# A change to a kernel

A Trainium2 kernel in raw Bass. Each change is traced through the code before it is run; then its result is given, and at the end why.

## The inputs

From the reference program:

~~~python
D_MODEL = 1024
BATCH = 1
SEQ = 512
DEPTH = 2
GRID_W = 64
ROPE_THETA = 10000.0
ATTN_HEADS = 8
ATTN_KV_HEADS = 2
ATTN_HEAD_DIM = 64
ATTN_WIDTH = ATTN_HEADS * ATTN_HEAD_DIM
KV_WIDTH = ATTN_KV_HEADS * ATTN_HEAD_DIM
Q_BLOCK = 128
CONV_CH = D_MODEL - ATTN_WIDTH
CONV_WIDTH = 31
CONV_PAD = CONV_WIDTH // 2
L0_IN = ATTN_WIDTH + 2 * KV_WIDTH + 2 * CONV_CH
RET_HEADS = 4
RET_KEY_DIM = D_MODEL // RET_HEADS
RET_VAL_DIM = 2 * RET_KEY_DIM
RET_QK_WIDTH = RET_HEADS * RET_KEY_DIM
RET_V_WIDTH = RET_HEADS * RET_VAL_DIM
L1_IN = 2 * RET_QK_WIDTH + 2 * RET_V_WIDTH
RET_CHUNK = 128
FFN_HIDDEN = -(-8 * D_MODEL // (3 * 256)) * 256
DEEPNORM_ALPHA = (2 * DEPTH) ** 0.25
DEEPNORM_BETA = (8 * DEPTH) ** -0.25
LN_EPS = 1e-5
RMS_EPS = 1e-6
kernel_name = 'hybrid_attn_conv_retention_encoder'
_drawn_inputs = setup_inputs
def setup_inputs(seed: int = 0) -> dict:
    key = jax.random.key(seed)
    ks = iter(jax.random.split(key, 40))
    def normal(shape, scale):
        return jax.random.normal(next(ks), shape, jnp.float32) * scale
    def gain(n):
        return 1.0 + normal((n,), 0.02)
    base_decay = jnp.asarray(np.log(1.0 - 2.0 ** (-5.0 - np.arange(RET_HEADS))), jnp.float32)
    d = D_MODEL
    inp = {}
    inp['x'] = normal((BATCH, SEQ, d), 1.0)
    inp['l0_w_in'] = normal((d, L0_IN), d ** -0.5)
    inp['l0_q_norm_g'] = gain(ATTN_HEAD_DIM)
    inp['l0_k_norm_g'] = gain(ATTN_HEAD_DIM)
    inp['l0_dw_w'] = normal((CONV_WIDTH, CONV_CH), CONV_WIDTH ** -0.5)
    inp['l0_dw_b'] = normal((CONV_CH,), 0.02)
    inp['l0_conv_norm_g'] = gain(CONV_CH)
    inp['l0_conv_norm_b'] = normal((CONV_CH,), 0.02)
    inp['l0_w_out'] = normal((ATTN_WIDTH + CONV_CH, d), (ATTN_WIDTH + CONV_CH) ** -0.5 * DEEPNORM_BETA)
    inp['l0_ln_mix_g'] = gain(d)
    inp['l0_ln_mix_b'] = normal((d,), 0.02)
    inp['l0_ffn_w_gate'] = normal((d, FFN_HIDDEN), d ** -0.5)
    inp['l0_ffn_w_up'] = normal((d, FFN_HIDDEN), d ** -0.5)
    inp['l0_ffn_w_down'] = normal((FFN_HIDDEN, d), FFN_HIDDEN ** -0.5 * DEEPNORM_BETA)
    inp['l0_ln_ffn_g'] = gain(d)
    inp['l0_ln_ffn_b'] = normal((d,), 0.02)
    inp['l1_w_in'] = normal((d, L1_IN), d ** -0.5)
    inp['l1_log_decay_fwd'] = base_decay * (1.0 + normal((RET_HEADS,), 0.05))
    inp['l1_log_decay_bwd'] = base_decay * (1.0 + normal((RET_HEADS,), 0.05))
    inp['l1_ret_norm_g'] = gain(RET_V_WIDTH)
    inp['l1_w_out'] = normal((RET_V_WIDTH, d), RET_V_WIDTH ** -0.5 * DEEPNORM_BETA)
    inp['l1_ln_mix_g'] = gain(d)
    inp['l1_ln_mix_b'] = normal((d,), 0.02)
    inp['l1_ffn_w_gate'] = normal((d, FFN_HIDDEN), d ** -0.5)
    inp['l1_ffn_w_up'] = normal((d, FFN_HIDDEN), d ** -0.5)
    inp['l1_ffn_w_down'] = normal((FFN_HIDDEN, d), FFN_HIDDEN ** -0.5 * DEEPNORM_BETA)
    inp['l1_ln_ffn_g'] = gain(d)
    inp['l1_ln_ffn_b'] = normal((d,), 0.02)
    return inp
def setup_inputs(seed=0):
    import zlib
    import numpy as np
    out = dict(_drawn_inputs(seed))
    spreads = {}
    factors = {'l0_q_norm_g': 8.0,
     'l0_k_norm_g': 8.0,
     'l0_dw_b': 8.0,
     'l0_conv_norm_g': 8.0,
     'l0_conv_norm_b': 8.0,
     'l1_ret_norm_g': 23.91,
     'l1_ln_mix_g': 2.69,
     'l1_ln_mix_b': 2.761,
     'l1_ln_ffn_g': 7.813,
     'l1_ln_ffn_b': 8.713}
    for name, (base, spread) in spreads.items():
        noise = np.random.default_rng([zlib.crc32(name.encode()), seed]).standard_normal(out[name].shape)
        drawn = base * np.exp(spread * noise) if base else spread * noise
        out[name] = __import__('jax').numpy.asarray(drawn.astype(out[name].dtype))
    for name, factor in factors.items():
        out[name] = (out[name] * factor).astype(out[name].dtype)
    return out
~~~

## The kernel

This version passes the check below. Parts that the changes do not touch are left out, as marked.

~~~python
from contextlib import ExitStack
import numpy as np
import concourse.bass as bass
from concourse import mybir
ALU = mybir.AluOpType
ACT = mybir.ActivationFunctionType
AX = mybir.AxisListType
F32 = mybir.dt.float32
F32R = mybir.dt.float32r
P = 128
SEQ = 512
D = 1024
TT = SEQ // P
KD = D // P
N = 512
HIDDEN = 2816
NH = HIDDEN // P
# ... lines 18 to 32 left out
C_DOWN0 = C_FFN0 + NH
C_RET = C_DOWN0 + NH // 2
C_OUT1 = C_RET + 6 * RH
C_FFN1 = C_OUT1 + 8
C_DOWN1 = C_FFN1 + NH
N_CHUNKS = C_DOWN1 + NH // 2
SEAMS = (C_OUT0, C_FFN0, C_RET, C_FFN1)
SIDE_A, SIDE_B = (0, 1, 4, 5), (2, 3, 6, 7)
# ... lines 41 to 54 left out
TAPS_AT[17] = TAPS_AT[19] = 2
ON_PE = [(2, k) for k in range(PE_TAPS)] + [(3, k) for k in range(TAPS)]
assert sum(TAPS_AT.values()) == len(ON_PE)
# ... lines 58 to 65 stand in the diff
    ctx = ExitStack()
    with ctx:
        top = [-(-nc.sbuf_base // 32) * 32]
# ... lines 69 to 109 left out
        KB = 1024
        h32 = place("h32", [P, NH, SEQ], F32, work)
# ... lines 112 to 118 left out
        gate32 = place("gate32", [P, 2, SEQ], F32, tmp_at)
        up32 = place("up32", [P, 2, SEQ], F32, tmp_at + 4 * KB)
# ... lines 121 to 181 left out
        hi_made = sem("hi_made")
        lo_made = sem("lo_made")
        seam_lo_made = sem("seam_lo_made")
        chunk_used = sem("chunk_used")
# ... lines 186 to 195 left out
        x_normed = sem("x_normed")
        resid_read = sem("resid_read")
        gate_made = sem("gate_made")
        h_made = sem("h_made")
# ... lines 200 to 207 left out
        mix_lo_made = sem("mix_lo_made")
# ... lines 209 to 277 left out
        g_read = sem("g_read")
        y_made = sem("y_made")
        y_turned = sem("y_turned")
# ... lines 281 to 292 stand in the diff
        W1, WO1 = by_row_tile(ins["l1_w_in"]), by_row_tile(ins["l1_w_out"])
        gate_w = [by_row_tile(ins[f"l{i}_ffn_w_gate"]) for i in range(2)]
        up_w = [by_row_tile(ins[f"l{i}_ffn_w_up"]) for i in range(2)]
        down_w = [by_row_tile(ins[f"l{i}_ffn_w_down"]) for i in range(2)]
        A0 = HEADS * HD + 2 * KV * HD
        class Chunk:
            def __init__(self, first, turn=0, stride=2):
                self.s = first % 2
                self.first = first
                self.c = first + stride * turn
                self.nth = first // 2 + stride // 2 * turn
                self.lo = self.c + 1 - 2 * sum(first >= seam for seam in SEAMS)
        def wait_split(eng, c):
# ... lines 306 to 309 left out
            eng.wait_ge(lo_made, Chunk(c).lo)
        def load(eng, ch, src, looped=False):
            if looped:
                eng.wait_ge(lo_made, ch.lo - 2)
            elif ch.first >= 2:
                wait_split(eng, ch.first - 2)
# ... lines 316 to 318 left out
        def make_hi(act, ch):
            act.wait_ge(raw_landed[ch.s], 16 * ch.nth + 16)
            if ch.first >= 2:
                act.wait_ge(chunk_used, ch.c - 1)
            act.activation(w_hi[ch.s][:], raw[ch.s][:], ACT.Copy).then_inc(hi_made, 1)
        def make_lo(eng, ch, made=lo_made):
            eng.wait_ge(hi_made, ch.c + 1)
            eng.tensor_tensor(w_lo[ch.s][:], raw[ch.s][:], f32(w_hi[ch.s][:]), ALU.subtract)\
               .then_inc(made, 1)
        def turn_bank(stage, t, half):
            return t + 4 * half if stage else (2, 6, 0, 4)[t] + half
# ... lines 330 to 336 stand in the diff
        block = ctx.enter_context(nc.Block())
        @block.sync
        def _(sp):
# ... lines 340 to 363 left out
            def ffn_loads(layer, c_ffn, c_down):
                for i in range(2):
                    for k, w in enumerate((gate_w[layer], up_w[layer])):
                        load(sp, Chunk(c_ffn + 2 * i + k), w[:, :, i * 256:i * 256 + 256])
                with sp.Fori(2, NH // 2) as i:
                    load(sp, Chunk(c_ffn, i), gate_w[layer][:, :, bass.ds(i * 256, 256)], looped=True)
                    load(sp, Chunk(c_ffn + 1, i), up_w[layer][:, :, bass.ds(i * 256, 256)], looped=True)
                for j in range(NH // 2):
                    if j == 2:
                        sp.wait_ge(x_normed, 8 * (2 * layer + 1))
# ... lines 374 to 380 left out
            sp.wait_ge(x_normed, 8 * 2)
# ... lines 382 to 396 left out
            for t in range(TT):
                for half in range(2):
                    sp.wait_ge(x_normed, 8 * 3 + 2 * t + half + 1)
# ... lines 400 to 403 left out
        def _(pool):
            own = [0]
            def mine(instruction):
                own[0] += 1
                instruction.then_inc(pool_own, 1)
                pool.wait_ge(pool_own, own[0])
# ... lines 410 to 417 left out
            for x in range(2):
                for out_half, (a, b) in enumerate(((0, 1), (1, 0))):
                    for in_half, table in enumerate((a, b)):
                        dims = slice(HD // 2 * in_half, HD // 2 * (in_half + 1))
                        nc.gpsimd.tensor_tensor(rope_gain[:, :, x, out_half, dims], rope0[:, :, table, :],
                                                qk_gain[:, x, dims].unsqueeze(1).broadcast_to([P, TT, HD // 2]), ALU.mult)\
                            .then_inc(rope_gain_made, 1)
            for t in range(TT):
# ... lines 426 to 428 left out
                for copy in range(2):
                    nc.gpsimd.tensor_tensor(k_roped[:, t, :, copy, :], k_turned[:, t, :].rearrange("p (h d) -> p h d", d=HD),
                                            k_rstd[:, t, :].unsqueeze(2).broadcast_to([P, KV, HD]), ALU.mult)\
# ... lines 432 to 459 left out
            def seam(d, c):
                norm_rstd(d, 0)
                norm_rstd(d, 1)
                make_lo(pool, Chunk(c), seam_lo_made)
                norm_rstd(d, 2)
                make_lo(pool, Chunk(c + 1), seam_lo_made)
                norm_rstd(d, 3)
            def fourth_sums(layer, c_ffn):
                def fourth_sum(i, up):
# ... lines 469 to 475 stand in the diff
            fourth_sums(0, C_FFN0)
            seam(1, C_RET)
            pool.wait_ge(x_normed, 8 * 2)
# ... lines 479 to 482 left out
            base = own[0]
            with pool.Fori(0, RH) as h:
                pool.wait_ge(ret_masked, 4 * h + FREE)
                nc.gpsimd.tensor_tensor(mask[:], ahead[:], decay[:, 0, bass.ds(h, 1)].broadcast_to([P, SPAN]), ALU.mult)\
                    .then_inc(pool_own, 1)
                nc.gpsimd.tensor_tensor(mask_b[:], behind[:], decay[:, 1, bass.ds(h, 1)].broadcast_to([P, SPAN]), ALU.mult)\
# ... lines 489 to 495 left out
            own[0] = base + 2 * RH
# ... lines 497 to 501 left out
        def _(act):
# ... lines 503 to 510 left out
            make_hi(act, Chunk(C_KV))
            for t in range(TT):
                xT_tile_hi(0, t)
            make_hi(act, Chunk(C_GLU[0]))
# ... lines 515 to 527 left out
            def glu_sigmoid(ct):
# ... lines 529 to 531 left out
                else:
                    act.wait_ge(chunk_used, C_GLU[p] + 1)
# ... lines 534 to 536 left out
            def query_square(t):
                act.wait_ge(part_made, PM_Q + t + 1) if t < TT - 1 else act.wait_ge(chunk_used, C_Q + 2)
# ... lines 539 to 545 left out
            for t in range(TT):
                act.wait_ge(part_made, PM_KV + t + 1) if t < TT - 1 else act.wait_ge(chunk_used, C_KV + 1)
# ... lines 548 to 550 left out
            make_hi(act, Chunk(C_GLU[0] + 1))
            glu_sigmoid(0)
            glu_sigmoid(1)
            make_hi(act, Chunk(C_Q))
# ... lines 555 to 578 left out
            def attention_step(s):
# ... lines 580 to 604 left out
                if s + 1 in OUT0_SPLIT_STEPS:
                    make_hi(act, Chunk(C_OUT0 + OUT0_SPLIT_STEPS.index(s + 1)))
# ... lines 607 to 636 left out
            def seam(d, c):
                variance(d, 0)
                variance(d, 1)
                make_hi(act, Chunk(c))
# ... lines 641 to 643 left out
                make_hi(act, Chunk(c + 1))
# ... lines 645 to 654 left out
            def swiglu(layer, c_ffn, c_down, pm):
                h0 = NH * layer
                def plain_gate(i, m):
                    if m == 0:
                        act.wait_ge(part_made, pm + 2 * i + 1)
                    else:
                        act.wait_ge(chunk_used, c_ffn + 2 * i + 1)
                    if i:
                        act.wait_ge(h_made, h0 + 2 * i + m - 1)
                    nc.scalar.activation(gate32[:, m, :], ps[:, m, :], ACT.Silu).then_inc(gate_made, 1)
# ... lines 665 to 678 stand in the diff
                    nc.scalar.activation(piece(ch, j, w_hi, sum_hi[(ch.first - c_ffn) % 2][:]),
                                         piece(ch, j, raw, w_sum[:].rearrange("p j k n -> p j (k n)")), ACT.Copy)\
                        .then_inc(piece_hi_made, 1)
                    if j == PIECES - 1:
                        act.sem_inc(hi_made, 1)
                def product_copy(i, up, n):
                    act.wait_ge(product_made, 3 * n + 1)
                    act.wait_ge(h_made, h0 + 2 * i)
                    nc.scalar.activation((gate32, up32)[up][:, 0, 0:256], ps[:, BANKS_OF[up][0], 0:256], ACT.Copy)\
                        .then_inc(product_copied, 1)
                def fast_gate(i, n):
                    act.wait_ge(tile_added, ADDS * n + ADDS)
                    nc.scalar.activation(gate32[:], gate32[:], ACT.Silu).then_inc(gate_made, 2)
                def rows_hi(j):
                    act.wait_ge(h_made, h0 + 2 * j + 2)
                    if j < 4:
                        act.wait_ge(chunk_used, c_down - 1 + (j > 0))
# ... lines 696 to 706 stand in the diff
                    if last:
                        product_copy(i, 1, n + 1)
                        make_hi(act, Chunk(c_down))
                        rows_hi(0)
                        fast_gate(i, n)
                    else:
                        piece_hi(later, n + 2, 0)
# ... lines 714 to 733 stand in the diff
                rows_hi(1)
                for j in range(2, NH // 2):
                    make_hi(act, Chunk(c_down + j))
                    rows_hi(j)
            for j in range(2):
                make_hi(act, Chunk(C_OUT0 + 2 + j))
            seam(0, C_FFN0)
            swiglu(0, C_FFN0, C_DOWN0, PM_FFN0)
            act.sem_inc(g_read, FREE)
# ... lines 743 to 746 left out
            def head(h, between=lambda: None):
                make_hi(act, Chunk(C_RET + 2, h, 6))
                for x, dst in ((0, rq_hi), (1, rk_hi)):
# ... lines 750 to 752 left out
                    if x == 0:
                        make_hi(act, Chunk(C_RET + 3, h, 6))
                act.wait_ge(exponent_made, h + 1)
                nc.scalar.activation(mask[:], mask[:], ACT.Exp).then_inc(mask_made, 1)
                make_hi(act, Chunk(C_RET + 4, h, 6))
                for t in range(TT):
                    if t < TT - 1:
                        act.wait_ge(part_made, PM_RET + 8 * h + 2 + t + 1)
                    else:
                        act.wait_ge(chunk_used, C_RET + 6 * h + 4)
                    nc.scalar.activation(rv_hi[:, t, :], ps[:, SIDE_B[t], :], ACT.Copy).then_inc(rv_hi_made, 1)
                make_hi(act, Chunk(C_RET + 5, h, 6))
# ... lines 765 to 769 left out
                make_hi(act, Chunk(C_RET + 6, h, 6))
                between()
                for t in range(TT):
                    if t < TT - 1:
                        act.wait_ge(part_made, PM_RET + 8 * h + 5 + t + 1)
                    else:
                        act.wait_ge(chunk_used, C_RET + 6 * h + 6)
# ... lines 777 to 780 left out
                    nc.scalar.activation(tmp[2 + t % 2][:], ps[:, SIDE_A[t], :], ACT.Silu).then_inc(g_read, 1)
            with act.Fori(0, RH - 1) as h:
                head(h)
                make_hi(act, Chunk(C_RET + 7, h, 6))
            head(RH - 1, lambda: [y_tile_hi(q) for q in range(4)])
            make_hi(act, Chunk(C_OUT1 + 1))
            for q in range(4, RH * TT):
                y_tile_hi(q)
                if q in (7, 11, 15):
                    make_hi(act, Chunk(C_OUT1 + (q + 1) // 4))
            for j in range(5, 8):
                make_hi(act, Chunk(C_OUT1 + j))
            seam(2, C_FFN1)
            swiglu(1, C_FFN1, C_DOWN1, PM_FFN1)
# ... lines 795 to 797 left out
        def _(dve):
            class Own:
                n, per_turn, turn = 0, 0, 0
                def value(self):
                    return self.n + self.per_turn * self.turn if self.per_turn else self.n
            own = Own()
            def mine(instruction, wait=True):
                instruction.then_inc(dve_own, 1)
                own.n += 1
                if wait:
                    dve.wait_ge(dve_own, own.value())
# ... lines 809 to 818 left out
            def conv(count):
                for ct, k in taps[tapped[0]:tapped[0] + count]:
                    if k == 0:
                        dve.wait_ge(par_landed, 16 * 6)
                        dve.wait_ge(z_made, ct + 1)
                        nc.vector.tensor_scalar(acc[:, ct, :], zpad[:, ct, k:k + SEQ], conv_par[:, ct, k:k + 1],
                                                conv_par[:, ct, TAPS:TAPS + 1], ALU.mult, ALU.add).then_inc(tap_done, 1)
                    else:
# ... lines 827 to 829 left out
                        nc.vector.scalar_tensor_tensor(acc[:, ct, :], zpad[:, ct, k:k + SEQ], conv_par[:, ct, k:k + 1],
                                                       acc[:, ct, :], ALU.mult, ALU.add).then_inc(tap_done, 1)
# ... lines 832 to 836 left out
            def glu_product(ct):
# ... lines 838 to 841 left out
                else:
                    dve.wait_ge(chunk_used, C_GLU[p] + 2)
                nc.vector.tensor_tensor(zpad[:, ct, PAD:PAD + SEQ], tmp[3 - m][:], ps[:, VALUE_BANKS[m], :],
                                        ALU.mult).then_inc(z_made, 1)
# ... lines 846 to 850 left out
            def rope_tile(t, x, bank, heads, out, made):
                src = ps[:, bank, 0:heads * HD].rearrange("p (h d) -> p h d", d=HD)
                turned_halves = []
                for half in range(2):
                    dst = tmp[half][:, 0:heads * HD].rearrange("p (h d) -> p h d", d=HD)
                    mine(nc.vector.tensor_tensor(dst, src, rope_gain[:, t, x, half, :].unsqueeze(1).broadcast_to([P, heads, HD]),
                                                 ALU.mult), wait=half == 1)
# ... lines 858 to 881 left out
            for g in range(KV):
                dve.wait_ge(k_hi_made, g + 1)
                nc.vector.scalar_tensor_tensor(k_lo[:, g, :], ps[:, K_BANKS[g], :], -1.0, f32(k_hi[:, g, :]),
                                               ALU.mult, ALU.subtract).then_inc(k_lo_made, 1)
# ... lines 886 to 944 left out
            def pair_scaled(p):
                dve.wait_ge(head_done, 2 * p + 2)
                dve.wait_ge(inv_copied, p + 1)
                nc.vector.tensor_tensor(o_pair[:], o_pair[:], ps[:, OUT_BANKS[p % 2], :], ALU.mult).then_inc(o_scaled, 1)
# ... lines 949 to 952 left out
            def variance(t, halves, made, eps):
                for i, x in enumerate(halves):
                    mine(nc.vector.bn_stats(stats[:, t, i, :], x), wait=(i == len(halves) - 1))
                if own.per_turn:
                    dve.sem_inc(stats_seen, 1)
# ... lines 958 to 962 left out
            def conv_normalised(t):
                dve.wait_ge(conv_rstd, t + 1)
                nc.vector.tensor_scalar(conv_norm[:, t, :], ps[:, SCORE_BANKS[t % 2], :], moments[:, t, 0:1], rstd[:, t:t + 1],
                                        ALU.subtract, ALU.mult).then_inc(conv_normed, 1)
# ... lines 967 to 982 left out
            for j in range(2):
                make_lo(dve, Chunk(C_OUT0 + 2 + j))
            def add_residual(t, half, made=None):
                cols = slice(N * half, N * half + N)
                added = nc.vector.scalar_tensor_tensor(x_tok[:, t, cols], x_tok[:, t, cols], ALPHA, ps[:, t + 4 * half, :],
                                                       ALU.mult, ALU.add, accum_out=x_sum[:, t, half:half + 1])
# ... lines 989 to 992 left out
            def layer_norm(d, tile_sums, halves=(0, 1), turn=True):
                def centre(t):
                    if turn and t == 2:
# ... lines 996 to 1000 left out
                    nc.vector.tensor_scalar(minus_mean[:, t:t + 1], *sums, -D ** -1.5, ALU.add, ALU.mult).then_inc(mean_made, 1)
                    mine(nc.vector.tensor_scalar(x_mean[:, t:t + 1], *sums, 1 / D, ALU.add, ALU.mult))
                    if turn and t == 2:
# ... lines 1004 to 1006 left out
                    for half in range(2):
                        cols = slice(N * half, N * half + N)
                        mine(nc.vector.scalar_tensor_tensor(ps[:, t + 4 * half, :], x_tok[:, t, cols], x_mean[:, t:t + 1],
                                                            ln_gb[:, 0, cols], ALU.subtract, ALU.mult), wait=(half == 1))
                def scale(t):
                    dve.wait_ge(rstd_made, 4 * d + t + 1)
                    for half in range(2):
                        cols = slice(N * half, N * half + N)
                        nc.vector.scalar_tensor_tensor(x_tok[:, t, cols], ps[:, t + 4 * half, :], rstd[:, t:t + 1],
                                                       ln_gb[:, 1, cols], ALU.mult, ALU.add).then_inc(x_normed, 1)
                for step, t in ((centre, 0), (scale, 0), (centre, 1), (scale, 1)) if turn else \
# ... lines 1018 to 1022 left out
                if turn:
                    for t in range(TT - 2, TT):
                        xT_tile_lo(d + 1, t)
            def sums(pm, c_last):
                def wait(t):
                    dve.wait_ge(part_made, pm + t + 1) if t < TT - 1 else dve.wait_ge(chunk_used, c_last + 1)
                return wait
            def swiglu(layer, c_ffn, c_down, pm):
                h0 = NH * layer
                def plain_up(i, m):
                    if m == 0:
                        dve.wait_ge(part_made, pm + 2 * i + 2)
                    else:
# ... lines 1036 to 1046 stand in the diff
                def piece_lo(ch, n, j):
                    dve.wait_ge(piece_hi_made, PIECES * n + j + 1)
                    made = nc.vector.tensor_tensor(piece(ch, j, w_lo, sum_lo[(ch.first - c_ffn) % 2][:]),
                                                   piece(ch, j, raw, w_sum[:].rearrange("p j k n -> p j (k n)")),
                                                   piece(ch, j, [f32(w[:]) for w in w_hi], f32(sum_hi[(ch.first - c_ffn) % 2][:])), ALU.subtract)
                    if j == PIECES - 1:
                        made.then_inc(lo_made, 1)
                def mix_lo_part(j):
                    dve.wait_ge(mix_hi_made, 4 * layer + j + 1)
                    spot = (slice(None), slice(0, 4), slice(256, 512))
                    dst, hi = (mix_lo[:, (0, 2, 1)[j]], mix_hi[:, (0, 2, 1)[j]]) if j < 3 else (xT_lo[spot], xT_hi[spot])
                    nc.vector.tensor_tensor(dst, x_mix[layer][:, min(j, 2)], f32(hi), ALU.subtract).then_inc(mix_lo_made, 1)
                def first_add(up, n):
                    dst, (a, b, c, d) = (gate32, up32)[up], BANKS_OF[up]
                    dve.wait_ge(product_made, 3 * n + 2)
                    dve.wait_ge(product_copied, n + 1)
                    nc.vector.tensor_tensor(dst[:, 0, 256:512], dst[:, 0, 0:256], ps[:, b, 0:256], ALU.add).then_inc(tile_added, 1)
                def other_adds(ch, up, n):
                    dst, (a, b, c, d) = (gate32, up32)[up], BANKS_OF[up]
                    dve.wait_ge(product_made, 3 * n + 3)
                    dve.wait_ge(tile_added, ADDS * n + 1)
                    nc.vector.tensor_tensor(dst[:, 1, 256:512], dst[:, 0, 256:512], ps[:, a, 256:512], ALU.add).then_inc(tile_added, 1)
                    dve.wait_ge(tile_added, ADDS * n + 2)
                    nc.vector.tensor_tensor(dst[:, 0, :], dst[:, 0, :], ps[:, d, :], ALU.add).then_inc(tile_added, 1)
                    dve.wait_ge(chunk_used, ch.c + 1)
                    nc.vector.tensor_tensor(dst[:, 1, 0:256], dst[:, 1, 256:512], ps[:, c, 0:256], ALU.add).then_inc(tile_added, 1)
                    dve.wait_ge(tile_added, ADDS * n + 4)
                    nc.vector.tensor_tensor(dst[:, :, 256:512], dst[:, :, 256:512],
                                            ps[:, c, 256:512].unsqueeze(1).broadcast_to([P, 2, 256]), ALU.add).then_inc(tile_added, 1)
# ... lines 1076 to 1091 stand in the diff
                    if not last:
                        weight_sums(later, n + 2)
                    other_adds(gate, 0, n)
                    if last:
                        make_lo(dve, Chunk(c_down))
                        rows_lo(0)
                    else:
                        for j in range(PIECES):
                            piece_lo(later, n + 2, j)
                    first_add(1, n + 1)
                    if not last:
                        weight_sums(later_up, n + 3)
                    other_adds(up, 1, n + 1)
                    fast_up(i, n + 1)
# ... lines 1106 to 1111 stand in the diff
                nc.vector.tensor_tensor(x_b12, x_b22, x_b12, ALU.subtract).then_inc(mix_made, 1)
                dve.wait_ge(mix_made, 4 * layer + 2)
                nc.vector.tensor_tensor(x_b22, x_b22, x_t1, ALU.subtract).then_inc(mix_made, 1)
                mix_lo_part(0)
                mix_lo_part(1)
                make_lo(dve, Chunk(c_ffn + 2))
# ... lines 1118 to 1139 stand in the diff
                for j in range(2, NH // 2):
                    make_lo(dve, Chunk(c_down + j))
                    rows_lo(j)
            layer_norm(0, sums(PM_OUT0, C_FFN0 - 1))
            swiglu(0, C_FFN0, C_DOWN0, PM_FFN0)
            layer_norm(1, sums(PM_DOWN0, C_RET - 1))
            dve.sem_inc(ret_masked, FREE)
            dve.sem_inc(o_normed, FREE)
            dve.wait_ge(rope1_landed, 16)
            start = own.n
            def y_tile_lo(q):
                dve.wait_ge(yT_hi_made, q + 1)
                nc.vector.scalar_tensor_tensor(yT_lo[q][:], ps[:, y_bank(q), :], ret_gain[:, q:q + 1], f32(yT_hi[q][:]),
                                               ALU.mult, ALU.subtract).then_inc(yT_lo_made, 1)
            def head(h, between=lambda: None):
                own.n, own.per_turn, own.turn = start, OWN_PER_HEAD, h
                cos, sin = rope1[:, 0, :], rope1[:, 1, :]
                for x, hi, lo in ((0, rq_hi, rq_lo), (1, rk_hi, rk_lo)):
                    make_lo(dve, Chunk(C_RET + 2 + x, h, 6))
                    dve.wait_ge(chunk_used, C_RET + 6 * h + x + 1)
                    x1, x2 = ps[:, SIDE_A[2 * x], :], ps[:, SIDE_A[2 * x + 1], :]
                    for half, op in ((0, ALU.subtract), (1, ALU.add)):
                        mine(nc.vector.tensor_tensor(tmp[0][:], (cos, sin)[half], x1, ALU.mult), wait=False)
                        mine(nc.vector.tensor_tensor(tmp[1][:], (sin, cos)[half], x2, ALU.mult))
                        nc.vector.tensor_tensor(tmp[2 + half][:], tmp[0][:], tmp[1][:], op).then_inc(rot_made, 1)
                        dve.wait_ge(rot_made, 4 * h + 2 * x + half + 1)
                    for half in range(2):
                        dve.wait_ge(rot_hi, 4 * h + 2 * x + half + 1)
                        nc.vector.tensor_tensor(lo[:, half, :], tmp[2 + half][:], f32(hi[:, half, :]), ALU.subtract)\
                            .then_inc(rot_lo, 1)
                make_lo(dve, Chunk(C_RET + 4, h, 6))
# ... lines 1171 to 1174 left out
                def masked(kt):
# ... lines 1176 to 1181 left out
                    nc.vector.scalar_tensor_tensor(tmp[kt % 2][:], ps[:, SIDE_A[kt], :], RK ** -0.5, mask[:, left:left + SEQ],
                                                   ALU.mult, ALU.mult).then_inc(ret_masked, 1)
# ... lines 1184 to 1192 left out
                make_lo(dve, Chunk(C_RET + 5, h, 6))
# ... lines 1194 to 1196 left out
                for t in range(TT):
                    dve.wait_ge(o_rstd, 4 * h + t + 1)
                    nc.vector.tensor_scalar(y_tok[:, bass.ds(h * TT * RV + t * RV, RV)], ps[:, SIDE_B[t], :], moments[:, t, 0:1],
                                            rstd[:, t:t + 1], ALU.subtract, ALU.mult).then_inc(o_normed, 1)
                make_lo(dve, Chunk(C_RET + 6, h, 6))
                between()
                for t in range(TT):
                    dve.wait_ge(g_read, 4 * h + t + 1 + FREE)
                    dve.wait_ge(o_normed, 4 * h + t + 1 + FREE)
                    y = y_tok[:, bass.ds(h * TT * RV + t * RV, RV)]
                    nc.vector.tensor_tensor(y, y, tmp[2 + t % 2][:], ALU.mult).then_inc(y_made, 1)
                assert own.n == start + OWN_PER_HEAD
            with dve.Fori(0, RH - 1) as h:
                head(h)
                make_lo(dve, Chunk(C_RET + 7, h, 6))
            head(RH - 1, lambda: [y_tile_lo(q) for q in range(4)])
            make_lo(dve, Chunk(C_OUT1 + 1))
            own.n = start + OWN_PER_HEAD * RH
            own.per_turn = 0
            for q in range(4, RH * TT):
                y_tile_lo(q)
                if q in (7, 11, 15):
                    make_lo(dve, Chunk(C_OUT1 + (q + 1) // 4))
# ... lines 1220 to 1229 left out
        def _(pe):
# ... lines 1231 to 1236 left out
            def turn(stage, t, ready=lambda half: None):
# ... lines 1238 to 1243 left out
            def feature_tiles(ch, banks, bank_free, tokens=slice(0, SEQ), final=True):
                hi, lo = weights(ch, KD)
                for m in range(2):
                    bank_free(m)
                    cols = slice(m * P, (m + 1) * P)
                    for k in range(KD):
                        last = product(ps[:, banks[m], tokens], (hi[:, k, cols], lo[:, k, cols]),
                                       (xT_hi[:, k, tokens], xT_lo[:, k, tokens]), k == 0, k == KD - 1)
                    if final:
                        last.then_inc(chunk_used if m else part_made, 1)
# ... lines 1254 to 1266 left out
            def token_tiles(chunks, banks, rows, cols, bank_free, after_first=lambda: None):
                for j, ch in enumerate(chunks):
                    pe.wait_ge(lo_made, ch.lo)
                    hi, lo = weights(ch, rows)
# ... lines 1271 to 1280 left out
                    last.then_inc(chunk_used, 1)
# ... lines 1282 to 1285 left out
            def out_part(sT, n, ch, k, row, t):
                hi, lo = weights(ch, 2)
# ... lines 1288 to 1294 left out
            def out_projection(c, n, sT, ready, stage, order, before_tiles):
                for j in range(n - 2):
# ... lines 1297 to 1309 left out
                    last.then_inc(chunk_used, 1)
                last_rows(c, n, sT, ready, stage)
            def last_rows(c, n, sT, ready, stage):
                for j, t in LAST_TAIL if stage is None else TAIL:
# ... lines 1314 to 1319 left out
                    if t == TT - 1:
                        last.then_inc(chunk_used, 1)
# ... lines 1322 to 1329 left out
            def turn_when_normed(stage, t):
                turn(stage, t, lambda half: pe.wait_ge(x_normed, 8 * (stage - 1) + 2 * t + half + 1))
            pe.wait_ge(pool_own, 2)
            def turn_when_landed(t):
                turn(0, t, lambda half: pe.wait_ge(x_landed[t], 16) if half == 0 else None)
# ... lines 1335 to 1499 left out
            last.then_inc(chunk_used, 1)
            for t in (2, 3):
                last = first_rows(1, t)
            last.then_inc(chunk_used, 1)
            last_rows(C_OUT0, 4, cat_row, lambda row: pe.wait_ge(swish_lo_made, row - 3), 1)
            def swiglu(layer, c_ffn, c_down, stage):
# ... lines 1506 to 1516 stand in the diff
                    return last
                def fast_chunk(i, up, first):
                    ch, n = Chunk(c_ffn + up, i), fast_nth(layer, i, up)
                    w = [w[ch.s][:].rearrange("p (k n) -> p k n", k=KD) for w in (w_hi, w_lo)]
                    a11, a12, s4, a22 = ([v[:, k0:k0 + 4, c:c + P] for v in w] for c, k0 in ((0, 0), (0, 4), (P, 0), (P, 4)))
                    s1, s2, s3 = ([s[up][:, j].rearrange("p (k n) -> p k n", n=P) for s in (sum_hi, sum_lo)] for j in range(3))
                    xT = (xT_hi, xT_lo)
                    b11, b21, b22, t4 = ([v[:, k0:k0 + 4, c:c + 256] for v in xT] for k0, c in ((0, 0), (4, 0), (4, 256), (0, 256)))
                    t1, t2, t3 = ([v[:, j] for v in (mix_hi, mix_lo)] for j in range(3))
                    b0, b1, b2, b3 = BANKS_OF[up]
# ... lines 1527 to 1535 stand in the diff
                    fast_product(ps[:, b1, 0:256], s2, t2).then_inc(product_made, 1)
                    fast_product(ps[:, b2, 256:512], s1, t1)
                    fast_product(ps[:, b3, 0:256], a12, b21)
# ... lines 1539 to 1552 stand in the diff
                    pe.wait_ge(tile_added, ADDS * (FAST * (layer + 1) - (tiles == (0, 1))))
                out_projection(c_down, NH // 2, lambda a, row: (h_hi, h_lo)[a][row // 2 % 4][:, row % 2, :],
                               lambda row: pe.wait_ge(h_lo_made, h0 + row // 2 + 1), stage, ((0, 1), (2, 3)), before_tiles)
            swiglu(0, C_FFN0, C_DOWN0, 2)
# ... lines 1557 to 1569 left out
            def queries_and_keys(h):
                for j in range(2):
                    ch = Chunk(C_RET + j, h, 6)
                    pe.wait_ge(lo_made, ch.lo)
                    feature_tiles(ch, SIDE_A[2 * j:2 * j + 2], lambda m, j=j: pe.wait_ge(g_read, 4 * h + 2 * j + m + 1))
            def rest_of_head(h, between=lambda: None):
# ... lines 1576 to 1578 left out
                for kt in range(TT):
                    for half in range(2):
                        last = product(ps[:, SIDE_A[kt], :], (rk_hi[:, half, kt * P:(kt + 1) * P], rk_lo[:, half, kt * P:(kt + 1) * P]),
# ... lines 1582 to 1594 left out
                token_tiles([Chunk(C_RET + 4, h, 6), Chunk(C_RET + 5, h, 6)], SIDE_A, 4, N, lambda t: None, between)
            first_tiles(2, [Chunk(C_RET + j) for j in range(2)], lambda j: wait_split(pe, C_RET + j),
                        lambda j, m: pe.wait_ge(g_read, 2 * j + m + 1), lambda t: turn_when_normed(2, t))
            with pe.Fori(0, RH - 1) as h:
# ... lines 1599 to 1602 left out
            def y_part(q, t):
                ch, k, tok = Chunk(C_OUT1 + q // 4), q % 4, slice(t * P, (t + 1) * P)
                hi, lo = weights(ch, 4)
                return product(ps[:, 4 * (q // 16) + t, :], (yT_hi[q % 16][:, tok], yT_lo[q % 16][:, tok]),
                               (hi[:, k, :], lo[:, k, :]), q % 16 == 0, q % 16 == 15)
            for q in range(24):
# ... lines 1609 to 1616 left out
                if q % 4 == 3:
                    last.then_inc(chunk_used, 1)
                if q + 4 < RH * TT:
                    turn_y(q + 4)
            for j, t in TAIL:
# ... lines 1622 to 1625 left out
                if t == TT - 1:
                    last.then_inc(chunk_used, 1)
# ... lines 1628 to 1668 left out
~~~

## The check

Each version is built for the chip and then run in the instruction-level simulator with its race detector on. The run must end, and the outputs must be finite and agree with the reference within bounds. A version can fail by a data race, a semaphore race, a deadlock, NaN or inf, wrong values, a read of memory that it has not written, or a refusal by the build. The simulator fills memory that was never written with NaN and refuses most reads of bytes that still belong to an earlier tile.

## Change 1, to the kernel above

~~~diff
--- before.py
+++ after.py
@@ -58,8 +58,8 @@
 OWN_PER_HEAD = 16
 DVE_TAPS = 3 * TAPS - PE_TAPS
 FREE = 4
-PLAIN = 2
-FAST = NH - 2 * PLAIN
+PLAIN = 3
+FAST = NH - PLAIN
 ADDS = 5
 PIECES = 2
 def build_encoder(nc, ins, out):
@@ -281,12 +281,12 @@
         yT_hi_made = sem("yT_hi_made")
         yT_lo_made = sem("yT_lo_made")
         PM_KV, PM_GLU, PM_Q, PM_OUT0, PM_FFN0 = 0, (3, 8), 5, 10, 13
-        PM_DOWN0 = PM_FFN0 + 2 * PLAIN
+        PM_DOWN0 = PM_FFN0 + PLAIN
         PM_RET = PM_DOWN0 + 3
         PM_OUT1A = PM_RET + RH * (2 + 3 + 3)
         PM_OUT1B = PM_OUT1A + 3
         PM_FFN1 = PM_OUT1B + 3
-        PM_DOWN1 = PM_FFN1 + 2 * PLAIN
+        PM_DOWN1 = PM_FFN1 + PLAIN
         def by_row_tile(w):
             return w.rearrange("(k p) n -> p k n", p=P)
         W0, WO0 = by_row_tile(ins["l0_w_in"]), by_row_tile(ins["l0_w_out"])
@@ -330,7 +330,7 @@
         def piece(ch, j, whole, sums):
             return whole[ch.s][:] if j else sums
         def fast_nth(layer, i, up):
-            return FAST * layer + 2 * (i - PLAIN) + up
+            return FAST * layer + 2 * i + up - PLAIN
         BANKS_OF = (SIDE_A, SIDE_B)
         def y_bank(q):
             return SIDE_B[q] if q < 4 else (6, 7, 4, 5)[q % 4]
@@ -469,7 +469,8 @@
                     w = raw[(c_ffn + up) % 2][:].rearrange("p (k n) -> p k n", k=KD)
                     pool.wait_ge(sums_made, fast_nth(layer, i, up) + 1)
                     nc.gpsimd.tensor_tensor(w[:, 0:4, P:2 * P], w[:, 4:8, 0:P], w_sum[:, 1], ALU.subtract).then_inc(fourth_made, 1)
-                with pool.Fori(PLAIN, NH // 2) as i:
+                fourth_sum(1, 1)
+                with pool.Fori(2, NH // 2) as i:
                     for up in range(2):
                         fourth_sum(i, up)
             seam(0, C_FFN0)
@@ -665,14 +666,14 @@
                 def mix_split(j):
                     act.wait_ge(mix_made, 4 * layer + j + 1)
                     if j == 3:
-                        act.wait_ge(chunk_used, c_ffn + 2 * PLAIN)
+                        act.wait_ge(chunk_used, c_ffn + PLAIN)
                     dst = mix_hi[:, (0, 2, 1)[j]] if j < 3 else xT_hi[:, 0:4, 256:512]
                     nc.scalar.activation(dst, x_mix[layer][:, min(j, 2)], ACT.Copy).then_inc(mix_hi_made, 1)
                 def piece_hi(ch, n, j, first=False):
                     if j == 0:
                         act.wait_ge(sums_made, n + 1)
                     if j == 0 or first:
-                        act.wait_ge(chunk_used, ch.c - 1 - (first and j == 0))
+                        act.wait_ge(chunk_used, ch.c - 1 - 2 * (first and j == 0))
                     if j:
                         act.wait_ge(raw_landed[ch.s], 16 * ch.nth + 16)
                         act.wait_ge(fourth_made, n + 1)
@@ -696,11 +697,9 @@
                     else:
                         act.wait_ge(chunk_used, c_down + j - 3)
                     nc.scalar.activation(h_hi[j % 4][:], h32[:, 2 * j:2 * j + 2, :], ACT.Copy).then_inc(h_hi_made, 1)
-                def fast_pair(i, first=False, last=False):
+                def fast_pair(i, last=False):
                     up, later = Chunk(c_ffn + 1, i), Chunk(c_ffn + 2, i)
                     n = fast_nth(layer, i, 0)
-                    if first:
-                        mix_split(3)
                     piece_hi(up, n + 1, 0)
                     product_copy(i, 0, n)
                     piece_hi(up, n + 1, 1)
@@ -714,20 +713,24 @@
                         product_copy(i, 1, n + 1)
                         piece_hi(later, n + 2, 1)
                         fast_gate(i, n)
+                third, fourth = (fast_nth(layer, 1, 1), fast_nth(layer, 2, 0))
                 copy_blocks(layer)
+                piece_hi(Chunk(c_ffn + 3), third, 0, first=True)
                 mix_split(0)
                 plain_gate(0, 0)
                 mix_split(1)
                 make_hi(act, Chunk(c_ffn + 2))
                 mix_split(2)
                 plain_gate(0, 1)
-                make_hi(act, Chunk(c_ffn + 3))
+                piece_hi(Chunk(c_ffn + 3), third, 1, first=True)
                 plain_gate(1, 0)
-                piece_hi(Chunk(c_ffn + 4), fast_nth(layer, PLAIN, 0), 0, first=True)
                 plain_gate(1, 1)
-                piece_hi(Chunk(c_ffn + 4), fast_nth(layer, PLAIN, 0), 1, first=True)
-                fast_pair(PLAIN, first=True)
-                with act.Fori(PLAIN + 1, NH // 2 - 1) as i:
+                mix_split(3)
+                piece_hi(Chunk(c_ffn + 4), fourth, 0)
+                product_copy(1, 1, third)
+                piece_hi(Chunk(c_ffn + 4), fourth, 1)
+                fast_pair(2)
+                with act.Fori(3, NH // 2 - 1) as i:
                     fast_pair(i)
                 fast_pair(NH // 2 - 1, last=True)
                 make_hi(act, Chunk(c_down + 1))
@@ -1036,11 +1039,14 @@
                         dve.wait_ge(chunk_used, c_ffn + 2 * i + 2)
                     dve.wait_ge(gate_made, h0 + 2 * i + m + 1)
                     nc.vector.tensor_tensor(h32[:, 2 * i + m, :], gate32[:, m, :], ps[:, 4 + m, :], ALU.mult).then_inc(h_made, 1)
-                def weight_sums(ch, n):
+                def weight_sums(ch, n, first=False):
                     w = raw[ch.s][:].rearrange("p (k n) -> p k n", k=KD)
                     a11, a21, a22 = w[:, 0:4, 0:P], w[:, 0:4, P:2 * P], w[:, 4:8, P:2 * P]
                     dve.wait_ge(raw_landed[ch.s], 16 * ch.nth + 16)
-                    dve.wait_ge(lo_made, ch.lo - 1)
+                    if first:
+                        dve.wait_ge(x_normed, 8 * (2 * layer + 1))
+                    else:
+                        dve.wait_ge(lo_made, ch.lo - 1)
                     mine(nc.vector.tensor_tensor(w_sum[:, 0], a21, a22, ALU.add), wait=False)
                     mine(nc.vector.tensor_tensor(w_sum[:, 2], a11, a21, ALU.subtract))
                     nc.vector.tensor_tensor(w_sum[:, 1], w_sum[:, 0], a11, ALU.subtract).then_inc(sums_made, 1)
@@ -1076,16 +1082,14 @@
                 def fast_up(i, n):
                     dve.wait_ge(gate_made, h0 + 2 * i + 2)
                     dve.wait_ge(tile_added, ADDS * n + ADDS)
-                    nc.vector.tensor_tensor(h32[:, bass.ds(2 * i, 2), :], gate32[:], up32[:], ALU.mult).then_inc(h_made, 2)
+                    nc.vector.tensor_tensor(h32[:, 2 * i:2 * i + 2, :] if isinstance(i, int) else h32[:, bass.ds(2 * i, 2), :], gate32[:], up32[:], ALU.mult).then_inc(h_made, 2)
                 def rows_lo(j):
                     dve.wait_ge(h_hi_made, NH // 2 * layer + j + 1)
                     nc.vector.tensor_tensor(h_lo[j % 4][:], h32[:, 2 * j:2 * j + 2, :], f32(h_hi[j % 4][:]), ALU.subtract)\
                         .then_inc(h_lo_made, 1)
-                def fast_pair(i, first=False, last=False):
+                def fast_pair(i, last=False):
                     gate, up, later, later_up = (Chunk(c_ffn + k, i) for k in range(4))
                     n = fast_nth(layer, i, 0)
-                    if first:
-                        mix_lo_part(3)
                     for j in range(PIECES):
                         piece_lo(up, n + 1, j)
                     first_add(0, n)
@@ -1106,6 +1110,8 @@
                 own_n = own.n
                 x_t1, x_b12, x_b22 = (x_mix[layer][:, j] for j in range(3))
                 tok0 = slice(0, 256)
+                third, fourth = (fast_nth(layer, 1, 1), fast_nth(layer, 2, 0))
+                weight_sums(Chunk(c_ffn + 3), third, first=True)
                 dve.wait_ge(block_copied, 4 * layer + 4)
                 mine(nc.vector.tensor_tensor(x_t1, x_b12, f32(xT_hi[:, 0:4, tok0]), ALU.subtract))
                 nc.vector.tensor_tensor(x_t1, x_t1, f32(xT_lo[:, 0:4, tok0]), ALU.subtract).then_inc(mix_made, 1)
@@ -1118,22 +1124,25 @@
                 mix_lo_part(2)
                 plain_up(0, 0)
                 plain_up(0, 1)
-                make_lo(dve, Chunk(c_ffn + 3))
+                piece_lo(Chunk(c_ffn + 3), third, 0)
+                piece_lo(Chunk(c_ffn + 3), third, 1)
                 mine(nc.vector.tensor_tensor(x_b22, f32(xT_hi[:, 4:8, tok0]), x_b22, ALU.subtract))
                 nc.vector.tensor_tensor(x_b22, x_b22, f32(xT_lo[:, 4:8, tok0]), ALU.add).then_inc(mix_made, 1)
-                weight_sums(Chunk(c_ffn + 4), fast_nth(layer, PLAIN, 0))
-                for j in range(PIECES):
-                    piece_lo(Chunk(c_ffn + 4), fast_nth(layer, PLAIN, 0), j)
-                weight_sums(Chunk(c_ffn + 5), fast_nth(layer, PLAIN, 1))
-                plain_up(1, 0)
-                plain_up(1, 1)
-                fast_pair(PLAIN, first=True)
+                weight_sums(Chunk(c_ffn + 4), fourth)
+                mix_lo_part(3)
+                piece_lo(Chunk(c_ffn + 4), fourth, 0)
+                piece_lo(Chunk(c_ffn + 4), fourth, 1)
+                first_add(1, third)
+                weight_sums(Chunk(c_ffn + 5), fourth + 1)
+                other_adds(Chunk(c_ffn + 3), 1, third)
+                fast_up(1, third)
+                fast_pair(2)
                 start = own.n
-                with dve.Fori(PLAIN + 1, NH // 2 - 1) as i:
-                    own.n, own.per_turn, own.turn = start, 4, i - (PLAIN + 1)
+                with dve.Fori(3, NH // 2 - 1) as i:
+                    own.n, own.per_turn, own.turn = start, 4, i - 3
                     fast_pair(i)
                     assert own.n == start + 4
-                own.n, own.per_turn = start + 4 * (NH // 2 - 1 - (PLAIN + 1)), 0
+                own.n, own.per_turn = start + 4 * (NH // 2 - 1 - 3), 0
                 fast_pair(NH // 2 - 1, last=True)
                 make_lo(dve, Chunk(c_down + 1))
                 rows_lo(1)
@@ -1506,11 +1515,9 @@
                 h0 = NH // 2 * layer
                 first_tiles(2 * layer + 1, [Chunk(c_ffn), Chunk(c_ffn + 1)], lambda j: wait_split(pe, c_ffn + j),
                             lambda j, m: None, lambda t: turn_when_normed(2 * layer + 1, t))
-                for j in range(2):
-                    ch = Chunk(c_ffn + 2 + j)
-                    pe.wait_ge(lo_made, ch.lo)
-                    feature_tiles(ch, SIDE_A[2 * j:2 * j + 2],
-                                  lambda m: pe.wait_ge(h_made, NH * layer + m + 1) if j else pe.wait_ge(gate_made, NH * layer + m + 1))
+                ch = Chunk(c_ffn + 2)
+                pe.wait_ge(lo_made, ch.lo)
+                feature_tiles(ch, SIDE_A[0:2], lambda m: pe.wait_ge(gate_made, NH * layer + m + 1))
                 def fast_product(dst, a, b):
                     for k in range(4):
                         last = product(dst, tuple(x[:, k] for x in a), tuple(x[:, k] for x in b), k == 0, k == 3)
@@ -1527,9 +1534,10 @@
                     pe.wait_ge(lo_made, ch.lo)
                     if first and up:
                         pe.wait_ge(block_copied, 4 * layer + 4)
+                        pe.wait_ge(mix_lo_made, 4 * layer + 3)
                     elif first:
-                        pe.wait_ge(h_made, NH * layer + 2 * PLAIN)
-                        pe.wait_ge(mix_lo_made, 4 * layer + 3)
+                        pe.wait_ge(gate_made, NH * layer + 4)
+                        pe.wait_ge(h_made, NH * layer + 2)
                     else:
                         pe.wait_ge(tile_added, ADDS * (n - 1))
                     fast_product(ps[:, b0, 0:256], a11, b11).then_inc(product_made, 1)
@@ -1539,14 +1547,16 @@
                     fast_product(ps[:, b3, 256:512], s4, b22)
                     pe.wait_ge(product_copied, n + 1)
                     fast_product(ps[:, b0, 256:512], s3, t3).then_inc(product_made, 1)
-                    if first and not up:
+                    if first and up:
                         pe.wait_ge(mix_lo_made, 4 * layer + 4)
                     fast_product(ps[:, b2, 0:256], a22, t4).then_inc(chunk_used, 1)
-                def fast_pair(i, first=False):
+                def fast_pair(i):
                     for up in range(2):
-                        fast_chunk(i, up, first)
-                fast_pair(PLAIN, True)
-                with pe.Fori(PLAIN + 1, NH // 2 - 1) as i:
+                        fast_chunk(i, up, False)
+                fast_chunk(1, 1, True)
+                fast_chunk(2, 0, True)
+                fast_chunk(2, 1, False)
+                with pe.Fori(3, NH // 2 - 1) as i:
                     fast_pair(i)
                 fast_pair(NH // 2 - 1)
                 def before_tiles(tiles):
~~~

### Trace

1. The diff, hunk by hunk.
- Constants: PLAIN 2→3, FAST 18→19 (NH = 22).
- PM_DOWN0 and PM_DOWN1 fall from PM_FFN+4 to PM_FFN+3.
- `fast_nth` = 19·layer + 2i + up − 3.
- Pool: extra `fourth_sum(1, 1)`; loop from 2.
- ACT `mix_split(3)` waits `chunk_used` ≥ c_ffn+3; the first `piece_hi` waits ch.c−3.
- ACT `fast_pair` loses `first`; the prologue splits chunk c_ffn+3 in pieces and adds `product_copy(1, 1, third)` into up32.
- DVE `weight_sums(first=True)` waits `x_normed` in place of `lo_made`.
- `fast_up` takes a static slice of h32 for integer i.
- DVE prologue: early `weight_sums` into w_sum, `plain_up(1, ·)` removed, `first_add`/`other_adds`/`fast_up` for pair 1.
- PE: one plain chunk c_ffn+2 (banks 0, 1), then `fast_chunk(1,1,True)` on SIDE_B and `fast_chunk(2,0,True)` on SIDE_A, with new waits.

2. Counts, layer 0, with c = c_ffn. third = 0, fourth = 1, and the last fast chunk is fast_nth(0,10,1) = 18; 19 chunks equal FAST. Layer 1 begins at third = 19. `part_made`: `plain_gate(0,0)` waits pm+1, `plain_up(0,0)` pm+2, `plain_gate(1,0)` pm+3, the last given by `feature_tiles` of chunk c+2; three increments match PLAIN. `gate_made` is 4 after the plain gates, then 2 per pair for i = 2..10: 22. `h_made` is 2, then 4 after `fast_up(1)`, then 22. `before_tiles` waits 5·18 or 5·19 = 95, the final `tile_added`. `own`: `mine` twice per `weight_sums`, twice per trip, 4 per turn; 7 turns for i = 3..9. All totals agree.

3. Can DVE reach its first `weight_sums`? It is now the first thing in DVE `swiglu` and waits `raw_landed[ch.s]` for chunk c+3. The load of c+3 runs `wait_split(eng, ch.first - 2)` for chunk c+1, whose lo part is made by Pool in `seam` on `seam_lo_made`, between `norm_rstd(d, 2)` and `norm_rstd(d, 3)`. That needs only `hi_made`, from ACT's `seam`, not DVE's `swiglu`. The load of c+2 ahead of it likewise waits on chunk c. The seam branch of `wait_split` (lines 306 to 309) is left out. On the printed lines the load is reachable.

4. Is w_sum free for that write in layer 1? Its previous readers include `piece_hi`, `piece_lo` and `fourth_sum` of layer 0's last chunk. DVE waited `piece_hi_made` for both pieces, and piece 1 waited `fourth_made`; many DVE waits on its own semaphores follow. In layer 0 the placement of w_sum is left out, so earlier tenants cannot be named; `dve.wait_ge(x_normed, 8 * (2 * layer + 1))` puts the write after the whole norm.

5. ACT's first `piece_hi(Chunk(c+3), third, 0, first=True)` waits `sums_made` ≥ 1 and `chunk_used` ≥ c+3−1−2 = c. It sits after `copy_blocks`, and DVE's sums do not need `block_copied`, so no cycle forms. It writes sum_hi[1]; `chunk_used` ≥ c_ffn means every earlier chunk is consumed. Piece 1 waits `chunk_used` ≥ c+2, freeing w_hi of chunk c+1, and `fourth_made` ≥ 1 from the new `fourth_sum(1, 1)`. DVE `piece_lo(c+3, third, 0)` reads w_sum and precedes `weight_sums(c+4)`, which waits `lo_made` ≥ lo(c+3), incremented by `piece_lo` piece 1. The overwrite of w_sum is ordered by that wait.

6. gate32 for pair 1. `plain_gate(1,0)` waits `part_made` ≥ pm+3 and `h_made` ≥ 1; `plain_gate(1,1)` waits `chunk_used` ≥ c+3 and `h_made` ≥ 2. Both `plain_up(0, m)` stand before any DVE wait on piece 1, and PE's chunk c+2 needs `make_lo(dve, Chunk(c_ffn + 2))`, which comes earlier. The reader `fast_up(1, 0)` waits `gate_made` ≥ 4 and `tile_added` ≥ 5. The next writer, `product_copy(2,0,1)`, waits `h_made` ≥ 4. Ordered both ways.

7. Banks of `fast_chunk(1,1,True)`: 2, 3, 6, 7. It waits `block_copied` ≥ 4 and `mix_lo_made` ≥ 3. `lo_made` ≥ lo(c+3) comes from a DVE instruction that waited on ACT's piece 1. `turn_bank` for stage ≥ 1 gives t + 4·half, so banks 2, 3, 6, 7 hold turned tiles 2 and 3, read by `xT_tile_hi`, `xT_tile_lo` and `copy_blocks`, whose bodies are left out. PE's plain products read xT_hi/xT_lo of all tokens first, so `xT_tile_hi` and `xT_tile_lo` were waited for, and `block_copied` ≥ 4 covers `copy_blocks`. The final product reads t4 = xT[0:4, 256:512] after `mix_lo_made` ≥ 4. `mix_split(3)` overwrites that spot after `chunk_used` ≥ c+3, when the last plain chunk is done, and the earlier fast products read b11, b21, b22, none of which is that spot.

8. Cycle test around `mix_split(3)`. ACT order: `plain_gate(1,1)`, `mix_split(3)` (needs `mix_made` ≥ 4), `piece_hi(c+4, 1, 0)` (needs `sums_made` ≥ 2, `chunk_used` ≥ c+3), `product_copy(1,1,0)` (needs `product_made` ≥ 1, `h_made` ≥ 2), `piece_hi(c+4, 1, 1)`. DVE gives `mix_made` 4 after both `piece_lo(c+3)`, then `weight_sums(c+4)` needs the load of c+4, which waits `lo_made` ≥ lo(c+2), met. `mix_lo_part(3)` needs `mix_split(3)`, reachable. DVE then blocks in `piece_lo(c+4, 1, 1)` on `piece_hi_made` ≥ 4. ACT's piece 1 waits `chunk_used` ≥ c+3, `raw_landed`, `fourth_made` ≥ 2, preceded by `product_copy`, whose `product_made` ≥ 1 PE gives at once. With j = 1 and first False no further `chunk_used` wait is issued, and piece 0's wait of c+3 covers w_hi of chunk c+2. PE never needs `tile_added` in this chunk. No cycle.

9. `product_copy(1,1,0)` reads bank 2 and writes up32[:,0,0:256]; PE's next write to bank 2 waits `product_copied` ≥ 1. `first_add(1,0)` reads bank 3 after `product_made` ≥ 2. `other_adds` reads bank 7 after `product_made` ≥ 3 and bank 6 after `chunk_used` ≥ c+4. The matmuls complete in program order, as the Trainium skill's page "TensorE: Matmul & The Clock Gate" states. up32 is fully rewritten before `fast_up` reads it.

10. `fast_chunk(2,0,True)` writes banks 0, 1, 4, 5. Banks 0 and 1 were read by `plain_gate(1, m)`: covered by `gate_made` ≥ 4. Banks 4 and 5 were read by `plain_up(0, m)`: covered by `h_made` ≥ 2. `fast_chunk(2,1,False)`, n = 2, waits `tile_added` ≥ 5, all adds of n = 0 on SIDE_B. Middle trip i = 5, gate n = 7 waits 30, the end of n = 5 on the same side; the last, n = 18, waits 85.

11. sum_hi[0] at `piece_hi(c+4, ·, 0)`: earlier readers lie in the previous layer. `weight_sums(c+5, 2)` waits lo(c+4), closing the reads of w_sum; its load waits lo(c+3). In layer 1 `ADDS * n` values continue from 95 with n = 19, and `first_add` there waits `product_made` ≥ 59 = 3·19+2.

12. Weighing. Counts agree, no wait cycle appears, and each reused bank has a covering wait. The riskiest new access is the early write of w_sum and sum_hi[1], whose placement against earlier tenants is not printed; it is closed on the printed lines by `dve.wait_ge(x_normed, 8 * (2 * layer + 1))` and the `chunk_used` ≥ c_ffn wait. A data race there remains possible; the forecast is a pass.

Verdict before the run: it passes the check (chance of passing: 66 in 100).

### Result

The version failed with a semaphore race.

~~~text
SemaphoreRace: Activation (I-1175) increments semaphore 110:hi_made from 14 to 15 and is not ordered after DVE (I-2503)'s wait for it >= 14, which can be met by Activation (I-1166) (incremented it to 14) and also by this update: on hardware the wait may pass after either.
~~~

## Trying a fix

The message says that ACT's I-1175 raises `hi_made` from 14 to 15 unordered with a DVE wait for 14. With `C_FFN0` likely 11, that wait is in `make_lo(dve, Chunk(c_ffn + 2))`, and I-1166 is the activation of `make_hi(act, Chunk(c_ffn + 2))`. I-1175 is `act.sem_inc(hi_made, 1)` in piece 1 of chunk c_ffn+3, a sequencer step that does not wait for that activation to complete. The change made this chunk a piece chunk and moved its `weight_sums` to the front of DVE's `swiglu`, so `fourth_made` no longer implies DVE's wait; `chunk_used` >= c_ffn+2 does not either. A repair must order the increment after that wait. ACT can wait for chunk c_ffn+2's `lo_made`; one line in `piece_hi` serves both layers. Later piece chunks follow `weight_sums` waits already behind it.

~~~diff
--- before.py
+++ after.py
@@ -675,4 +675,6 @@
                     if j == 0 or first:
                         act.wait_ge(chunk_used, ch.c - 1 - 2 * (first and j == 0))
+                    if j and first:
+                        act.wait_ge(lo_made, ch.lo - 1)
                     if j:
                         act.wait_ge(raw_landed[ch.s], 16 * ch.nth + 16)
~~~

DVE's `make_lo` of chunk c_ffn+2 increments `lo_made` only after its wait on `hi_made`, so the later `sem_inc` is ordered. No cycle appears: that `make_lo` needs only mix splits 0 and 1 and `make_hi`, all earlier on ACT. The next `lo_made` increment needs piece 1, hence follows the new wait. Counts stay unchanged. The remaining risk is a hidden data race on the early `w_sum` or `sum_hi` writes, whose placement is not printed. Chance of passing: 80 in 100.

The patched version passed the check.

The run confirms that the wait on `lo_made` cures the fault: the increment now follows DVE's wait. It also holds back piece 1's Copy, which needs no such order; a wait just before `sem_inc` would order enough. "A repair must order the increment after that wait" is too strict: it may also follow the increments that the wait counted, so `act.wait_ge(hi_made, ch.c)` just before `sem_inc` would do. "moved its `weight_sums`" is false: this chunk had no `weight_sums` before, and the change added one at the front. "needs only mix splits 0 and 1 and `make_hi`" is false: `block_copied` and `raw_landed` are needed too. "likely 11" rests on an unprinted constant, but the patch touches only this call and its pass bears the reading out. The patched version was not run on a chip.

## Why change 1 failed

Where all increments are 1 and the wait is for at least a value, as on `hi_made`, an increment that a wait did not count must follow that wait or the increments it counted. The Trainium skill's page "PSUM — Partial Sum Buffer" states that semaphore ops run on the sequencer and can fire before earlier engine instructions complete. Before the change, this chunk's increment rode on `make_hi`'s activation. On a chip nothing printed stops the count passing while the Copy still writes `w_hi`, giving a wrong `w_lo`.

The trace in hindsight. Step 5 stood on the faulty call: "Piece 1 waits `chunk_used` ≥ c+2, freeing w_hi of chunk c+1, and `fourth_made` ≥ 1". It checked the buffers and passed over the call's last line, `act.sem_inc(hi_made, 1)`. Step 2's "All totals agree" left `hi_made` out, and totals say nothing of which update meets a wait. The printed DVE order showed the gap.

Step 8's "ACT's piece 1 waits `chunk_used` ≥ c+3" is false, as the step's own later sentence shows: piece 0 has that wait. Step 3's "That needs only `hi_made`" is false too: Pool's `make_lo` of chunk c+1 stands behind `norm_rstd(d, 0)` to `norm_rstd(d, 2)`, though the load was reachable, as the patched run shows. The bank and tile counts of step 10 hold. The w_sum and sum_hi[1] race held possible in step 12 was not reported; the patched version keeps those writes and passed.

To carry over. When a change moves a call containing a standalone `sem_inc`, puts such a call in place of an increment attached to an instruction, or hoists the producer of a wait in front of it, list the waits on that semaphore at the preceding value or a lower one and find the chain that puts the increment after each of them, or after the increments that they counted.
